# A change to a kernel

A Trainium2 kernel in raw Bass. Each change is traced through the code before it is run; then its result is given, and at the end why.

## The inputs

From the reference program:

~~~python
D_MODEL = 1024
BATCH = 1
SEQ = 512
DEPTH = 1
DEC_BATCH = 8
DEC_SEQ = 4
PAST_LEN = 256
PAGE_SIZE = 128
A_HEADS = 4
A_DQK = 128
A_DV = 256
A_CHUNK = 64
B_HEADS = 16
B_KV = 4
B_REP = B_HEADS // B_KV
B_HD = 64
CMP_BLOCK = 64
SEL_BLOCK = 64
N_SEL = 16
WINDOW = 512
SEL_QBLOCK = 64
WIN_QBLOCK = 128
P_HEADS = 8
P_NKEYS = 128
P_EXPERTS = P_NKEYS * P_NKEYS
P_DKEY = 256
P_DHALF = P_DKEY // 2
P_TOPK = 16
P_TBLOCK = 256
DN_ALPHA = (2.0 * DEPTH) ** 0.25
DN_BETA = (8.0 * DEPTH) ** -0.25
LN_EPS = 1e-5
NEG = -1e30
SPLIT_SIZES = (A_HEADS * A_DQK, A_HEADS * A_DQK, A_HEADS * A_DV, A_HEADS, A_HEADS, A_HEADS * A_DV,
               B_HEADS * B_HD, 2 * B_KV * B_HD, 2 * B_KV * B_HD, 2 * B_KV * B_HD, 3 * B_HEADS)
D_IN = sum(SPLIT_SIZES)
kernel_name = "hybrid_mlstm_nsa_peer_step"
~~~

The reference program's inputs, by name, type and shape:

~~~text
x_prompt: float32 [1, 512, 1024]
x_sample: float32 [8, 4, 1024]
cache_cmp_kv: float32 [20, 128, 2, 4, 64]
cache_slc_kv: float32 [20, 128, 2, 4, 64]
cache_win_kv: float32 [8, 256, 2, 4, 64]
state_C: float32 [8, 4, 128, 256]
state_n: float32 [8, 4, 128]
state_m: float32 [8, 4]
page_table: int32 [8, 2]
w_in: float32 [1024, 5688]
b_in: float32 [5688]
norm_a_g: float32 [1024]
nsa_pe: float32 [2, 64, 64]
nsa_w_cmp: float32 [2, 64, 64, 64]
w_br_a: float32 [1024, 1024]
w_br_b: float32 [1024, 1024]
w_merge: float32 [1024, 2048]
w_out: float32 [1024, 1024]
ln1_g: float32 [1024]
ln1_b: float32 [1024]
peer_wq: float32 [1024, 2048]
peer_keys: float32 [8, 2, 128, 128]
peer_u: float32 [16384, 1024]
peer_v: float32 [16384, 1024]
ln2_g: float32 [1024]
ln2_b: float32 [1024]
~~~

## The kernel

This version passes the check below. Parts that the changes do not touch are left out, as marked.

~~~python
import itertools
from contextlib import ExitStack
import numpy as np
import concourse.bass as bass
from concourse import mybir
ALU = mybir.AluOpType
ACT = mybir.ActivationFunctionType
AX = mybir.AxisListType
F32 = mybir.dt.float32
F32R = mybir.dt.float32r
I32 = mybir.dt.int32
U32 = mybir.dt.uint32
P = 128
D = 1024
DC = D // P
TP = 512
DB, DS = 8, 4
TS = DB * DS
T = TP + TS
ND = 3
TD = ND * 128
# ... lines 22 to 29 left out
BH, KV, REP, HD = 16, 4, 4, 64
# ... lines 31 to 56 left out
def place(nc):
# ... lines 58 to 70 left out
    s.bqT = at("bqT", 1280, [P, BH // 2, T])
# ... lines 72 to 102 left out
def stage_project(nc, s, io):
# ... lines 104 to 134 left out
    cmp0, ig_tile, k_last = TILES.index(("cmp", 0)), TILES.index(("ig", 0)), TILES.index(("k", 3))
    sem = Semaphores(nc)
    with ExitStack() as ctx:
# ... lines 138 to 162 left out
        def _(sp):
# ... lines 164 to 172 left out
            for g in range(3, NGROUPS):
                wait_used(sp, g - 3)
                load_w(g)
                if g == 4:
                    for i in range(3):
                        sp.dma_start(rbias[:, i, :], io.b_rows[i].partition_broadcast(P)).then_inc(r_in, 16)
# ... lines 179 to 390 left out
        def _(pool):
# ... lines 392 to 419 left out
            for k, (name, i) in enumerate(TILES):
# ... lines 421 to 444 left out
                elif (name, i) == ("bq", 7):
                    pool.wait_ge(dve_done, dve_units[unit_at[k] + 2])
                    pool.dma_start(io.bq_rows, s.bq_new[:, :, :]).then_inc(bq_out, 16)
# ... lines 448 to 468 left out
def stage_mlstm(nc, s, io):
# ... lines 470 to 482 left out
    mrow, brow = at("mrow", r4 + 8416, [AH, T]), at("brow", r4 + 8960, [AH, T])
    lfrow, arow = at("lfrow", r4 + 4128, [AH, T]), at("arow", r4 + 4672, [AH, T])
    keep, lift = at("keep_mask", r4 + 6080, [AH, T]), at("lift_mask", r4 + 7392, [AH, T])
    small = [r4 + 9504]
    def tiny(name, shape):
        off, size = small[0], int(np.prod(shape[1:]))
        small[0] += -(-size // 8) * 8
        return at(name, off, shape)
    an = tiny("an", [P, NT, AH])
    en = tiny("en", [P, NT, AH])
    wt = tiny("wt", [P, 4, AH])
    wsi = tiny("wsi", [P, 2, AH])
    ab = tiny("ab", [P, AH, DB])
    n0T = tiny("n0T", [P, DB, AH])
    nout = tiny("nout", [P, DB, AH])
    pn = tiny("pn", [P, AH])
    mv = tiny("mv", [P, AH, NT, 2])
    st6 = tiny("st6", [P, NT, 6])
    den = tiny("den", [P, AH, NT])
    rec = tiny("rec", [P, AH, NT])
    rstd = tiny("rstd", [P, AH, NT])
    nbias = tiny("nbias", [P, AH, NT])
    m0 = tiny("m0", [AH, DB])
    abr = tiny("abr", [AH, DB])
    wsl = tiny("wsl", [P, AH])
    n0 = at("n0", 1000, [DB * AH, DQK])
    nrow = at("nrow", 1128, [DB * AH, DQK])
    nds = at("nds", r4 + 9976, [P, DV + 1])
    pnrow = at("pnrow", r4 + 4128, [AH, DQK])
    gw_raw, gw_lo, gw_hi = s.gw_raw, s.gw_lo, s.gw_hi
    gst = at("gate_stage", 8704, [P, 2, T])
    GT = 2 * DC
    fill_at, filled = {}, 0
    for key, steps in ([("scan", 24), ("cols", 8)] +
                       [((h, k), n) for h in range(AH)
                        for k, n in (("c", 16), ("e3", 8), ("e2", 4), ("e1", 4), ("e0", 4), ("g", 4), ("u", 8), ("end", 8))]):
        fill_at[key] = (filled, filled + steps)
        filled += steps
    assert filled == 16 * GT
    sem = Semaphores(nc)
    with ExitStack() as ctx:
        f_abs, f_log, masks, lf_ready, m_ready, cols_psum, cols_read, an_ready, wt_ready = (
            sem("f_abs"), sem("f_log"), sem("seg_masks"), sem("lf_ready"), sem("m_ready"), sem("cols_psum"),
            sem("cols_read"), sem("an_ready"), sem("wt_ready"))
        m_bcast, dist_ready, weight_ready, scores, p_ready = (sem("m_bcast"), sem("dist_ready"), sem("weight_ready"),
                                                              sem("ml_scores"), sem("p_ready"))
        prep_ready, kws_done, kw_ready, c0_ready, c_psum, pc_ready, pn_done = (
            sem("prep_ready"), sem("kws_done"), sem("kw_ready"), sem("c0_ready"), sem("c_psum"), sem("pc_ready"),
            sem("pn_done"))
        out_psum, out_act, out_dve, upd_psum, upd_used, c_new = (sem("out_psum"), sem("out_act"), sem("out_dve"),
                                                                 sem("upd_psum"), sem("upd_used"), sem("c_new"))
        chain, var_ready, sqrt_done, scale_ready, norm_dve, norm_act = (sem("ml_chain"), sem("var_ready"), sem("sqrt_done"),
                                                                        sem("scale_ready"), sem("norm_dve"), sem("norm_act"))
        n_turned, n_copied, y_psum, y_done = sem("n_turned"), sem("n_copied"), sem("y_psum"), sem("y_done")
        table_in = sem("cmp_table_in")
        marks = sem("sample_marks")
# ... lines 539 to 546 stand in the diff
        score_at = [(2, 0), (3, 0), (4, 0), (4, 256)]
        update_bank = [0, 5, 2, 3]
        def done_tiles(key):
            return range(fill_at[key][0] // 16, fill_at[key][1] // 16)
        @block.sync
        def _(sp):
            def load_c(h):
                if h >= 2:
                    sp.wait_ge(c_sent[h % 2], 16)
                sp.dma_start(c0[:, h % 2, :, 0:DV], io.state_C[:, h].rearrange("b p v -> p b v")).then_inc(c_in[h % 2], 16)
            def load_w(n):
                sp.dma_start(gw_raw[:, n % 3, :, :].rearrange("p c a -> p (c a)"), io.merge_tiles[n]).then_inc(gw_in[n % 3], 16)
            sp.dma_start(m0[:, :], io.state_m.rearrange("b h -> h b"), allow_slow_non_contiguous=True).then_inc(m0_in, 16)
            sp.dma_start(n0[:, :], io.state_n.rearrange("b h d -> (b h) d")).then_inc(n0_in, 16)
            load_c(0)
            load_c(1)
            sp.dma_start(s.cmp_table[:, :], io.page_table.rearrange("b n -> (b n)").unsqueeze(0)).then_inc(table_in, 16)
            sp.dma_start(s.cmp_pe[:, :, :], io.pe_cols).then_inc(s.pe_in, 16)
            sp.wait_ge(table_in, 16)
            for n in range(GT):
                sp.wait_ge(g_evac, 2 * n + 2)
                sp.dma_start(io.gate_pre[n], gst[:, n % 2, :]).then_inc(g_sent[n % 2], 16)
                if n + 3 < GT:
                    sp.wait_ge(g_psum, 2 * n + 2)
                    load_w(n + 3)
                if n in (6, 10):
                    load_c(2 if n == 6 else 3)
                if n == 13:
                    sp.wait_ge(c_sent[0], 32)
                    for i in range(4):
# ... lines 577 to 583 stand in the diff
            for i in range(4, 8):
# ... lines 585 to 591 stand in the diff
                pool.wait_ge(gwh_done, n - 1)
                pool.tensor_tensor(gw_lo[:, n % 3, :, :], gw_raw[:, n % 3, :, :], gw_hi[:, n % 2, :, :].bitcast(F32),
                                   ALU.subtract).then_inc(gwl_done, 1)
            def prepare(h):
                if h:
                    pool.wait_ge(upd_psum, 2 * h)
                    pool.wait_ge(out_psum, 6 * (h - 1) + 1)
                pool.tensor_scalar(kws[:, :], s.kn[:, 4, h * DQK:(h + 1) * DQK], wsi[:, 0, h:h + 1], None, ALU.mult)\
                    .then_inc(kws_done, 1)
                pool.tensor_copy(qb[:, :].rearrange("p (b x) -> p b x", b=DB)[:, :, 0:DS],
                                 s.qT[:, h, TP:T].rearrange("p (b t) -> p b t", b=DB))
                pool.wait_ge(kws_done, h + 2)
                pool.tensor_tensor(kwb[:, :, :], kws[:, :].unsqueeze(1).broadcast_to([P, 2, DQK]),
                                   s.inside[:, 0, :].unsqueeze(2).broadcast_to([P, 2, DQK]), ALU.mult).then_inc(prep_ready, 1)
            pool.memset(keep[:, :], 1.0).then_inc(masks, 1)
            pool.memset(lift[:, :], 0.0).then_inc(masks, 1)
            pool.wait_ge(masks, 2)
            pool.memset(keep[:, TP:T:DS], 0.0)
            pool.memset(lift[:, TP:T:DS], -BIG).then_inc(masks, 1)
            pool.memset(qb[:, :], 0.0).then_inc(kws_done, 1)
            pool.wait_ge(kws_done, 1)
            flat = s.inside[:, :, :].rearrange("p r i -> p (r i)")
            pool.affine_select(out=s.inside[:, :, :], in_=s.ones[:, 0:8].rearrange("p (r i) -> p r i", r=4),
                               compare_op=ALU.is_ge, fill=0.0, base=0, pattern=[[-36, 4], [-16, 2]],
                               channel_multiplier=1).then_inc(marks, 1)
            pool.wait_ge(marks, 1)
            pool.affine_select(out=s.inside[:, :, :], in_=s.inside[:, :, :], compare_op=ALU.is_ge, fill=0.0, base=DS - 1,
                               pattern=[[36, 4], [16, 2]], channel_multiplier=-1).then_inc(marks, 1)
            pool.wait_ge(marks, 2)
            pool.tensor_tensor(flat[:, 0:4], flat[:, 0:4], flat[:, 4:8], ALU.add).then_inc(marks, 1)
            pool.wait_ge(marks, 3)
            pool.tensor_tensor(flat[:, 0:2], flat[:, 0:2], flat[:, 2:4], ALU.add).then_inc(marks, 1)
            pool.wait_ge(marks, 4)
            for n in done_tiles("scan"):
                low(n + 2)
            pool.wait_ge(cols_read, 1)
            pool.dma_start(io.p_m.rearrange("a h -> h a"), brow[:, TP - 1:TP], allow_slow_non_contiguous=True).then_inc(small_out, 16)
            pool.dma_start(io.s_m.rearrange("b h -> h b"),
                           brow[:, TP:T].rearrange("h (b t) -> h b t", b=DB)[:, :, DS - 1],
                           allow_slow_non_contiguous=True).then_inc(small_out, 16)
            prepare(0)
            for n in done_tiles("cols"):
                low(n + 2)
            for h in range(AH):
                for n in done_tiles((h, "c")):
                    if n + 2 < GT:
                        low(n + 2)
                pool.wait_ge(pc_ready, h + 1)
                pool.dma_start(io.p_C[0, h].rearrange("p (a b) -> p a b", a=4), s.kn[:, 0:4, h * DQK:h * DQK + 64]).then_inc(c_out, 16)
                for k in ("e3", "e2", "e1", "e0", "g", "u", "end"):
                    for n in done_tiles((h, k)):
                        if n + 2 < GT:
                            low(n + 2)
                pool.wait_ge(c_new, h + 1)
                pool.dma_start(io.s_C[:, h].rearrange("b p v -> p b v"), c0[:, h % 2, :, 0:DV]).then_inc(c_sent[h % 2], 16)
                if h + 1 < AH:
# ... lines 648 to 657 left out
        def _(pe):
            def fill(key):
                for step in range(*fill_at[key]):
# ... lines 661 to 664 left out
                    if dc == 0:
                        if n >= 2:
                            pe.wait_ge(gwl_done, n - 1)
                        if u:
                            pe.wait_ge(g_evac, u)
# ... lines 670 to 672 left out
                    if dc == DC - 1:
                        last.then_inc(g_psum, 1)
# ... lines 675 to 758 left out
            pe.wait_ge(g_evac, 2 * GT)
# ... lines 760 to 900 left out
        def _(act):
            def high(n):
                act.wait_ge(gw_in[n % 3], 16 * (n // 3 + 1))
                act.copy(gw_hi[:, n % 2, :, :], gw_raw[:, n % 3, :, :]).then_inc(gwh_done, 1)
            def gates(key):
                for u in range(fill_at[key][0] // 8, fill_at[key][1] // 8):
                    n, half = u // 2, u % 2
                    t0, nt = TSPLIT[half]
                    act.wait_ge(g_psum, u + 1)
                    if half == 0 and n >= 2:
                        act.wait_ge(g_sent[n % 2], 16 * (n // 2))
                    act.copy(gst[:, n % 2, t0:t0 + nt], ps[:, 1, 0:nt]).then_inc(g_evac, 1)
# ... lines 913 to 939 left out
                    act.wait_ge(out_psum, 6 * h + 2 + k)
                    act.copy(s.vn[:, j, h, :], ps[:, 6 + (k + 1) % 2, 0:DV + 1]).then_inc(out_act, 1)
                for k in ("g", "u", "end"):
                    gates((h, k))
            act.wait_ge(var_ready, 2)
            act.activation(rstd[:, :, 0:4], rstd[:, :, 0:4], ACT.Sqrt)
            act.activation(rstd[0:TS, :, 4], rstd[0:TS, :, 4], ACT.Sqrt).then_inc(sqrt_done, 1)
            act.wait_ge(scale_ready, 1)
            for j in range(NT):
                r = ROWS[j]
                for h in range(1, AH):
                    last = act.activation(normalised(j, h), s.vn[0:r, j, h, 0:DV], ACT.Identity, bias=nbias[0:r, h, j:j + 1],
                                          scale=rstd[0:r, h, j:j + 1])
                last.then_inc(norm_act, 1)
    sem.clear()
def place_attention(s):
    at = s.at
    s.ybT = at("ybT", 25728, [P, DC, T])
    s.kcB = at("kcB", 14144, [P, 16 + KV * 32])
    s.kcS = at("kcS", 30112, [HD, DB, KV, 4])
    s.vbd = at("vbd", 30240, [P, BH, HD])
    s.vcn = at("vcn", 31264, [8, 4, KV, HD])
    s.hm = at("hm", 32288, [P, BH])
    s.gden = at("gden", 32304, [P, NT, 48])
    s.att = a0 = 36992
    s.dist = at("dist", a0, [P, TP])
    s.bias = at("abias", a0 + 512, [P, 2, 2, TP])
    s.cdist = at("cdist", a0 + 5632, [P, 4, 8])
    s.valid = at("cvalid", a0 + 5664, [P, 4, 8])
    s.smp_k = [at("smp_k_slc", 9984, [P, 4, NPG, KV, PAGE]), at("smp_k_win", 18688, [P, 4, NPG, KV, PAGE])]
    s.smp_v = [at("smp_v_slc", 32544, [P, 4 * 2 * NPG, KV * HD]), at("smp_v_win", 47392, [P, 4 * 2 * NPG, KV * HD])]
    s.smp_bias = at("smp_bias", 51488, [P, PAST + TS])
    s.smp_newd = at("smp_newd", 51776, [P, 4, TS])
    s.smp_cbias = at("smp_cbias", 51904, [P, 8])
    s.smp_q = at("smp_q", 51912, [HD, 4, BH, 8])
    s.smp_qd = at("smp_qd", 52424, [P, 4, BH, 8])
    s.smp_table = at("smp_table", 52936, [1, DB * NPG], I32)
def stage_compress(nc, s, io):
    place_attention(s)
    at, a0 = s.at, s.att + 2560
    NPAGES, NB = DB * NPG, KV * 8
    LP = CB // 2
    xs, wc, pes, table = s.cmp_xs, s.cmp_w, s.cmp_pe, s.cmp_table
    vcT = at("vcT", a0 + 64, [HD, KV, REP, 8])
    vsT = at("vsT", a0 + 192, [HD, KV, DB, 4])
    pcol = at("pcol", a0 + 320, [P, 2])
    slope_row = s.slope_row = at("slope_row", 936, [P, BH])
    sbias, newd, cbias, qs, qd = s.smp_bias, s.smp_newd, s.smp_cbias, s.smp_q, s.smp_qd
    cols = at("cols_s", a0 + 352, [P, 16])
    icol = at("icol", a0 + 368, [P, 8], I32)
    tmp = at("stmp", a0 + 376, [P, BH])
    v1 = at("nv1", a0 + 392, [P, 4, TS])
    v2 = at("nv2", a0 + 520, [P, 4, TS])
    slope, t4, b2, nb2, t8 = (cols[:, i:i + 1] for i in range(5))
    sem = Semaphores(nc)
    with ExitStack() as ctx:
# ... lines 996 to 1001 stand in the diff
        @block.sync
        def _(sp):
            for i in range(8, 12):
# ... lines 1005 to 1010 stand in the diff
                               pattern=[[-8, BH]], channel_multiplier=1).then_inc(masks, 1)
            pool.wait_ge(masks, 1)
            pool.affine_select(out=s.hm[:, :], in_=s.hm[:, :], compare_op=ALU.is_ge, fill=0.0, base=7,
                               pattern=[[8, BH]], channel_multiplier=-1)
            for h in range(BH):
                last = pool.memset(slope_row[:, h:h + 1], -SLOPES[h])
            last.then_inc(masks, 1)
            pool.memset(s.kcB[:, :], 0.0)
            pool.memset(qd[:, :, :, :], 0.0).then_inc(blank, 1)
            pool.iota(icol[:, 0:1], pattern=[[0, 1]], base=0, channel_multiplier=1)
            pool.iota(sbias[:, 0:PAST], pattern=[[-1, PAST]], base=PAST, channel_multiplier=0,
                      allow_small_or_imprecise_dtypes=True)
            pool.iota(newd[:, :, :], pattern=[[8, 4], [-1, TS]], base=0, channel_multiplier=0,
                      allow_small_or_imprecise_dtypes=True)
            pool.iota(cbias[:, :], pattern=[[0, 2], [-CB, 4]], base=PAST - CB + 1, channel_multiplier=0,
                      allow_small_or_imprecise_dtypes=True).then_inc(made, 1)
            pool.iota(s.dist[:, :], pattern=[[-1, TP]], base=384, channel_multiplier=1,
                      allow_small_or_imprecise_dtypes=True)
            pool.iota(s.cdist[:, :, :], pattern=[[P, 4], [-CB, 8]], base=1 - CB, channel_multiplier=1,
                      allow_small_or_imprecise_dtypes=True).then_inc(dist_made, 1)
            pool.wait_ge(dist_made, 1)
            pool.affine_select(out=s.dist[:, :], in_=s.dist[:, :], compare_op=ALU.is_ge, fill=BIG, base=384,
                               pattern=[[-1, TP]], channel_multiplier=1).then_inc(dist_made, 1)
            pool.affine_select(out=s.valid[:, :, :], in_=s.ones[:, 0:32].rearrange("p (i n) -> p i n", i=4),
                               compare_op=ALU.is_ge, fill=0.0, base=1 - CB, pattern=[[P, 4], [-CB, 8]],
                               channel_multiplier=1)
            pool.affine_select(out=s.cdist[:, :, :], in_=s.cdist[:, :, :], compare_op=ALU.is_ge, fill=BIG, base=1 - CB,
                               pattern=[[P, 4], [-CB, 8]], channel_multiplier=1)
            pool.wait_ge(dist_made, 2)
            for p in range(2):
                for e in range(2):
                    pool.tensor_scalar(s.bias[:, p, e, :], s.dist[:, :], SLOPES[2 * p + e], None, ALU.mult)
        @block.tensor
        def _(pe):
            def blocks(prompt):
                for l in range(LP):
                    for kv in range(2):
                        half, bank = slice(HD * kv, HD * kv + HD), 2 * kv + prompt
                        out = ps[half, bank, 0:NB + 1] if prompt else ps[half, bank, 0:P]
                        x = s.cmpX[:, kv, l, :] if prompt else xs[:, :, kv, l, :]
                        last = pe.matmul(out, wc[:, kv, l, :], x, start=(l == 0), stop=(l == LP - 1))
                last.then_inc(sums, 1)
            for kv in range(2):
                pe.wait_ge(w_in[kv], 16)
            blocks(1)
            pe.wait_ge(page_in, 16 * NPAGES)
            blocks(0)
            pe.wait_ge(vrep_ready, 1)
            pe.transpose(ps[:, 7, 0:HD], vcT[:, :, :, :].rearrange("e g r n -> e (g r n)"), s.ident[0:HD, 0:HD])
            for j in range(4):
                for g in range(KV):
                    last = pe.transpose(ps[0:8, 4 + j // 2, ((j % 2) * KV + g) * HD:((j % 2) * KV + g + 1) * HD],
                                        vsT[:, g, 2 * j:2 * j + 2, :].rearrange("e b n -> e (b n)"), s.ident[0:HD, 0:HD])
            last.then_inc(v_psum, 1)
        @block.vector
        def _(dve):
            step = Count()
# ... lines 1068 to 1082 stand in the diff
            dve.tensor_scalar(icol[:, 2:3], icol[:, 0:1], 2, 1, ALU.logical_shift_right, ALU.bitwise_and)
            dve.tensor_scalar(icol[:, 3:4], icol[:, 0:1], 7, None, ALU.bitwise_and)
            link(dve.tensor_tensor(tmp[:, :], s.hm[:, :], slope_row[:, :], ALU.mult))
            dve.tensor_copy(t4, icol[:, 1:2])
            dve.tensor_copy(b2, icol[:, 2:3])
            dve.tensor_copy(t8, icol[:, 3:4])
            link(dve.tensor_reduce(slope, tmp[:, :], AX.X, ALU.add))
            dve.tensor_scalar(b2, b2, BIG, None, ALU.mult)
            link(dve.tensor_scalar(newd[:, :, :], newd[:, :, :], t8, None, ALU.add))
            link(dve.tensor_scalar(nb2, b2, -1.0, BIG, ALU.mult, ALU.add))
            x = sbias[:, 0:PAST]
            link(dve.tensor_scalar(x, x, t4, slope, ALU.add, ALU.mult))
            for wrong, c in ((b2, 0), (nb2, 1)):
                x = cbias[:, 4 * c:4 * c + 4]
                link(dve.tensor_scalar(x, x, t4, wrong, ALU.add, ALU.add))
                link(dve.tensor_scalar(x, x, slope, None, ALU.mult))
            dve.tensor_scalar(v1[:, :, :], newd[:, :, :], 0.0, BIG, ALU.is_lt, ALU.mult)
            link(dve.tensor_scalar(v2[:, :, :], newd[:, :, :], t4, BIG, ALU.is_gt, ALU.mult))
# ... lines 1101 to 1106 stand in the diff
            src = ps[0:HD, 1, 0:NB].rearrange("e (g n) -> e g n", g=KV)
            keys = s.kcB[:, 16:16 + KV * 32].rearrange("p (g x) -> p g x", x=32)
            link(dve.tensor_scalar(keys[0:HD, :, 0:8], src, pcol[0:HD, 0:1], None, ALU.add))
            dve.tensor_copy(keys[HD:P, :, 8:16], keys[0:HD, :, 0:8])
# ... lines 1111 to 1116 stand in the diff
                src = ps[half, 2 * kv, 0:P].rearrange("e (b h g n) -> e h b g n", b=DB, h=NPG, g=KV)
                for h in range(NPG):
                    dst = s.kcS[:, :, :, 2 * h:2 * h + 2] if kv == 0 else \
                        vsT[:, :, :, 2 * h:2 * h + 2].rearrange("e g b n -> e b g n")
                    last = dve.tensor_scalar(dst, src[:, h], pcol[half, kv:kv + 1], None, ALU.add)
            last.then_inc(vrep_ready, 1)
            dve.wait_ge(v_psum, 1)
            dve.tensor_copy(s.vbd[:, 0, :], ps[:, 7, 0:HD]).then_inc(v_read, 1)
        @block.scalar
        def _(act):
            for i in range(12, NPAGES):
                pg = act.value_load(table[0:1, i:i + 1], min_val=0, max_val=io.cache_cmp_T.shape[0] - 1)
                src = io.cache_cmp_T[bass.ds(pg, 1)].rearrange("o p kv x -> (o p) (kv x)")
                act.dma_start(xs[:, i, :, :, :].rearrange("p kv l x -> p (kv l x)"), src).then_inc(page_in, 16)
            act.wait_ge(v_psum, 1)
            for q in range(2):
                act.copy(s.vcn[:, 2 * q:2 * q + 2, :, :].rearrange("k j g e -> k (j g e)"), ps[0:8, 4 + q, :]).then_inc(v_read, 1)
    sem.clear()
def half_of(x, h):
    return x[HD * (h % 2):HD * (h % 2) + HD]
def place_merge(s):
    at = s.at
    s.mw_raw = at("m_raw", 47488, [P, 2, 2, DC, P])
    s.mw_lo = at("m_lo", 47488, [P, 2, 2, DC, P], F32R)
    s.mw_hi = [at("m_hi0", 18688, [P, 2, DC, P], F32R), at("m_hi1", 14336, [P, 2, DC, P], F32R)]
    s.y_raw = [s.yaT, s.ybT]
    s.y_lo = [at("m_yalo", 5632, [P, DC, T], F32R), at("m_yblo", 25728, [P, DC, T], F32R)]
    s.y_hi = [at("m_yahi", 32640, [P, DC, T], F32R), at("m_ybhi", 1280, [P, DC, T], F32R)]
    s.mT = at("mT", 36992, [P, DC, T])
    wo_at, hi_at = [[41344, 43392], [30080, 45440]], [[16384, 20736], [47488, 49536]]
    s.wo = [[at(f"wo{q}{c}", wo_at[q][c], [P, 4, 512]) for c in range(2)] for q in range(2)]
    s.wo_lo = [[at(f"wo_lo{q}{c}", wo_at[q][c], [P, 4, 512], F32R) for c in range(2)] for q in range(2)]
    s.wo_hi = [[at(f"wo_hi{q}{c}", hi_at[q][c], [P, 4, 512], F32R) for c in range(2)] for q in range(2)]
    s.mT_lo = at("mT_lo", 36992, [P, DC, T], F32R)
    s.mT_hi = [at(f"mT_hi{dc}", a, [P, T], F32R)
               for dc, a in enumerate([22784, 23328, 23872, 24416, 24960, 51584, 52128, 13248])]
def stage_attend(nc, s, io):
    place_merge(s)
    at, a0 = s.at, s.att
    EB = 4
    NP = BH // 2
    W = PAST + TS
    dist, bias, cdist, valid = s.dist, s.bias, s.cdist, s.valid
    pt = at("pt", a0 + 2560, [P, 2, 2, TP])
    pc = at("pc", a0 + 4608, [P, 4, BH, 8])
    pcT = at("pcT", a0 + 5120, [P, TP])
    csT = at("csT", a0 + 5120, [P, TP])
    cb = at("cbias", a0 + 5696, [P, 4, BH, 8])
    cm = at("cmax", a0 + 6208, [P, 4, BH])
    ex = at("ex", a0 + 6304, [P, EB, 2, TP])
    sel = at("sel", a0 + 5696, [TS, 4, BH, 8])
    pts = [at("pt_s0", a0 + 4608, [P, 2, 2, P]), at("pt_s1", a0 + 5696, [P, 2, 2, P])]
    os = at("o_s", 14080, [P, HD])
    mx, rs, rr = at("amx", 53024, [P, EB, 4]), at("ars", 53040, [P, EB, 4]), at("arr", 53056, [P, EB, 4])
    gd = at("gd", 53072, [P, 4, 4])
    tmp = at("gtmp", 53088, [P, 3, BH])
    qs, qd, sbias, newd, scbias = s.smp_q, s.smp_qd, s.smp_bias, s.smp_newd, s.smp_cbias
# ... lines 1174 to 1184 left out
    SMP_END = last_of[items.index(("s", 3))]
    Y_AT = [SMP_END + 4 + 2 * dc for dc in range(DC)]
    sem = Semaphores(nc)
    with ExitStack() as ctx:
# ... lines 1189 to 1194 left out
        blank, os_done, os_psum = sem("pts_blank"), sem("os_done"), sem("os_psum")
# ... lines 1196 to 1225 left out
        def _(pool):
# ... lines 1227 to 1237 left out
            for e in range(2):
                pool.memset(pts[e][:, :, :, :], 0.0).then_inc(blank, 1)
# ... lines 1240 to 1243 left out
        def _(pe):
            def scores(u):
# ... lines 1246 to 1249 left out
                if kind == "p":
                    for e in range(2):
                        last = pe.matmul(ps[:, b0 + e, 0:(i + 1) * P], half_of(s.bqT, e)[:, x, i * P:(i + 1) * P],
# ... lines 1253 to 1258 left out
                for g in range(KV):
                    rows = slice(32 * g, 32 * g + 32)
                    pe.matmul(ps[rows, b0, W:W + 8], qs[:, x, 4 * g:4 * g + 4, :].rearrange("d h t -> d (h t)"),
                              s.kcS[:, 2 * x:2 * x + 2, g, :], start=True, stop=True)
                for br in range(2):
                    for g in range(KV):
                        rows, q = slice(32 * g, 32 * g + 32), qd[:, x, 4 * g:4 * g + 4, :].rearrange("d h t -> d (h t)")
# ... lines 1266 to 1326 left out
            for r in range(2):
                for g in range(KV):
                    c = 32 * g + 16 * (1 - r)
                    last = pe.matmul(ps[32 * g:32 * g + 32, 7, :], s.kcB[:, c:c + 32], s.bqT[:, 2 * g + r, 0:TP],
# ... lines 1331 to 1362 left out
        def _(dve):
# ... lines 1364 to 1451 left out
            for u in range(NU):
# ... lines 1453 to 1471 left out
                if u in Y_AT:
                    dc = Y_AT.index(u)
# ... lines 1474 to 1480 left out
        def _(act):
# ... lines 1482 to 1497 left out
            def copy_turned(u):
# ... lines 1499 to 1508 left out
                if x == 0:
                    act.wait_ge(blank, 2)
# ... lines 1511 to 1531 left out
            for u in range(NU):
# ... lines 1533 to 1546 left out
                if u in Y_AT:
                    dc = Y_AT.index(u)
# ... lines 1549 to 1562 left out
    sem = Semaphores(nc)
# ... lines 1564 to 1682 left out
def stage_norm1(nc, s, io):
# ... lines 1684 to 1687 left out
    hr = at("hr", 34688, [P, 2, D])
    gb = at("ln1_gb", 26800, [P, 2, D])
# ... lines 1690 to 1698 left out
    sem = Semaphores(nc)
    with ExitStack() as ctx:
        x_in, gb_in, o_psum, o_read, chain, eps_done, sqrt_done = ([sem("n_x0"), sem("n_x1")], sem("n_gb"), sem("n_psum"),
# ... lines 1702 to 1709 left out
        SMP = TILE.index(4)
        N_DENSE = [sum(t < ND for t in TILE[:k]) for k in range(NT + 1)]
# ... lines 1712 to 1715 left out
        def _(sp):
# ... lines 1717 to 1719 left out
            sp.dma_start(gb[:, 0, :], io.ln1_g.partition_broadcast(P)).then_inc(gb_in, 16)
            sp.dma_start(gb[:, 1, :], io.ln1_b.partition_broadcast(P)).then_inc(gb_in, 16)
# ... lines 1722 to 1732 left out
        def _(pool):
            for k, t in enumerate(TILE):
# ... lines 1735 to 1740 left out
                pool.dma_start(io.h_rows[t * P:t * P + ROWS[t], :], hr[0:ROWS[t], k % 2, :]).then_inc(h_sent[k % 2], 16)
        @block.tensor
        def _(pe):
# ... lines 1744 to 1774 left out
            def turn(k):
                t = TILE[k]
                pe.wait_ge(h_ready, k + 1)
                for q in range(2):
                    n = 2 * k + q
                    if n >= 4:
                        pe.wait_ge(t_hi, n - 3)
                        if TILE[k - 2] < ND:
                            pe.wait_ge(t_lo, 2 * N_DENSE[k - 2] + q + 1)
                    for c in range(4):
                        last = pe.transpose(ps[:, 4 + n % 4, c * P:c * P + ROWS[t]],
                                            hr[0:ROWS[t], k % 2, (4 * q + c) * P:(4 * q + c + 1) * P],
# ... lines 1787 to 1809 left out
        def _(dve):
# ... lines 1811 to 1829 left out
            dve.wait_ge(gb_in, 32)
            for k, t in enumerate(TILE):
                r = ROWS[t]
                dve.wait_ge(x_in[k % 2], 16 * (k // 2 + 1))
                if k == SMP:
                    dve.wait_ge(row_done, 4)
                    dve.scalar_tensor_tensor(out=hr[0:r, k % 2, :], in0=xr[0:r, k % 2, :], scalar=DN_ALPHA, in1=hr[0:r, k % 2, :],
                                             op0=ALU.mult, op1=ALU.add).then_inc(o_read, 1)
                else:
# ... lines 1839 to 1842 left out
                    for q in range(2):
                        last = dve.scalar_tensor_tensor(out=hr[0:r, k % 2, q * 512:(q + 1) * 512],
# ... lines 1845 to 1848 left out
                norm_rows(dve, link, hr[0:r, k % 2, :], st, mv, rs, eps_done, sqrt_done, k, gb[:, 0, :], gb[:, 1, :], r)\
# ... lines 1850 to 1856 left out
        def _(act):
            def high(k):
                t = TILE[k]
                for q in range(2):
# ... lines 1861 to 1864 left out
                    if t < ND:
# ... lines 1866 to 1885 left out
            for g in range(4):
                act.copy(hr[0:TS, SMP % 2, 256 * g:256 * g + 256], ps[32 * g:32 * g + 32, 2 * (SMP % 2), 0:256]).then_inc(row_done, 1)
# ... lines 1888 to 1925 left out
def stage_peer(nc, s, io):
# ... lines 1927 to 1986 left out
    hs = at("h_s", 5040, [TS, D])
    gb = at("ln2_gb", 9648, [P, 2, D])
# ... lines 1989 to 1998 left out
    hr = at("h2", 944, [P, 3, D])
# ... lines 2000 to 2029 left out
    sem = Semaphores(nc)
    with ExitStack() as ctx:
# ... lines 2032 to 2042 left out
        oh_raw, oh_ready, g_psum, g_done = sem("onehots_raw"), sem("onehots"), sem("gt_psum"), sem("gt_done")
# ... lines 2044 to 2050 left out
        hs_in, gb_in = sem("hs_in"), sem("ln2_gb_in")
# ... lines 2052 to 2055 left out
        o_psum, y_psum, hr_in = sem("eo_psum"), sem("ey_psum"), sem("hr_in")
# ... lines 2057 to 2069 left out
        def _(sp):
# ... lines 2071 to 2085 left out
            sp.dma_start(h3_raw[:, :], io.h_rows[TD:TP, :]).then_inc(h3_in, 16)
            for p0 in range(0, P, TS):
                sp.dma_start(hp[p0:p0 + TS, :], io.h_rows[TP:T, :]).then_inc(hp_in, 16)
            for q in range(3, NQ // 2):
                sp.wait_ge(q_psum, 4 * (q - 2))
                sp.dma_start(ring[:, q % 3, :, :], io.peer_wq[:, q * QW:(q + 1) * QW].rearrange("(c p) n -> p c n", p=P))\
                  .then_inc(w_in[q % 3], 16)
            for n in range(2, UB):
                sp.wait_ge(q_psum, min(2 * (NQ - 4 + n + 1), 2 * NQ))
                load_u(n)
            for n in range(NCH):
                if n + UB < NCH:
                    sp.wait_ge(h_psum, n + 1)
                    load_u(n + UB)
                if n % 2:
                    c = n % GJ - 1
                    sp.wait_ge(gelu_done, n + 1)
                    sp.dma_start(io.gelus[n // GJ, :, c * TD:(c + 2) * TD], gas[:, n // 2 % 2, :, :].rearrange("p c t -> p (c t)"))\
                      .then_inc(ga_sent[n // 2 % 2], 16)
                for b, i in pieces(n):
                    if i == 0:
                        sp.wait_ge(g_done, QD * (b + 1))
                    gs = slice(NG // NPIECE * i, NG // NPIECE * (i + 1))
                    sp.dma_start(io.gates[gs, :, b * TB * GJ:(b + 1) * TB * GJ].rearrange("g p x -> p g x"),
                                 gbuf[b % 2][:, gs, :, :].rearrange("p g t j -> p g (t j)")).then_inc(g_sent[b % 2], 16)
                if n == PACK_AT + 2:
                    sp.wait_ge(h3_ready, 2)
                    sp.dma_start(hp[:, :], io.h_rows[TD:TP, :]).then_inc(h3_in, 16)
                if n in V0_AT:
                    if n == V0_AT[0]:
                        sp.wait_ge(topk_done, 1)
                    load_v_piece(0, V0_AT.index(n))
                if n == SL_AT:
                    for b in range(2):
                        sp.wait_ge(g_sent[b], 16 * NPIECE * (NTB // 2))
                    for c in range(2):
                        sp.wait_ge(ga_sent[c], 16)
                    load_gates(0)
                    load_gelus(0)
                if n in V1_AT:
                    load_v_piece(1, V1_AT.index(n))
                if n == NCH - 4:
                    load_gates(1)
                    for c in range(2):
                        sp.wait_ge(ga_sent[c], 16 * 2)
                    load_gelus(1)
            def load_inputs(g):
                sp.wait_ge(turned, g - 1)
                load_gates(g)
                sp.wait_ge(w_mul, g - 1)
                for c in range(2):
                    sp.wait_ge(ga_sent[c], 16 * (g + 1))
                load_gelus(g)
            load_inputs(2)
            for g in range(2, NG):
                if g + 1 < NG:
# ... lines 2142 to 2157 stand in the diff
            sp.wait_ge(y_ready, 2)
            sp.dma_start(io.y_prompt[0, TD:TP, :], y3[:, :]).then_inc(y_sent, 16)
            for t in range(ND):
                sp.wait_ge(y_ready, t + 3)
                sp.dma_start(io.y_prompt[0, t * P:(t + 1) * P, :], hr[:, t, :]).then_inc(y_sent, 16)
            sp.wait_ge(y_sent, 16 * NT)
        @block.gpsimd
        def _(pool):
            pool.iota(i16[:, :], pattern=[[1, TOPK]], base=0, channel_multiplier=0,
                      allow_small_or_imprecise_dtypes=True).then_inc(iotas, 1)
            pool.iota(i128[:, :], pattern=[[1, PK]], base=0, channel_multiplier=0,
                      allow_small_or_imprecise_dtypes=True).then_inc(iotas, 1)
            def gather(i):
                if i == 0:
                    pool.wait_ge(idx_ready, 1)
                if i == 4:
                    pool.wait_ge(h3_ready, 1)
                if i == EARLY:
                    pool.wait_ge(q_psum, 2 * NQ)
                    pool.wait_ge(sc_psum, 4 * NT)
                if i == HALF3:
                    pool.wait_ge(idx_ready, 3)
                if i >= 5:
                    pool.wait_ge(rows_done, i - 4)
                row, landed, _ = row_place(i)
                c = column(i)
                pool.indirect_dma_start(out=row[:, :], out_offset=None, in_=io.peer_u if i < U_END else io.peer_v,
                                        in_offset=bass.IndirectOffsetOnAxis(ap=sidx[:, c:c + 1], axis=0))\
                    .then_inc(landed, 16)
            def low(n):
                pool.wait_ge(uh_done, n + 1)
                pool.tensor_tensor(u_lo[n % UB][:, :, :], u_raw[n % UB][:, :, :], u_hi[:, n % UH, :, :].bitcast(F32),
                                   ALU.subtract).then_inc(ul_done, 1)
            fetches = itertools.count()
            def fetch(k):
                for _ in range(k):
                    gather(next(fetches))
            for x in range(2, NQ):
                pool.wait_ge(qh_done, x - 1)
                pool.tensor_tensor(wq_lo[:, x % 2, :, :], ring[:, (x // 2) % 3, :, (x % 2) * P:(x % 2 + 1) * P],
                                   wq_hi[:, x % 2, :, :].bitcast(F32), ALU.subtract).then_inc(ql_done, 1)
                if x >= NQ - 3:
                    fetch(2)
            low(0)
            low(1)
            fetch(1)
            for n in range(2, NCH):
                low(n)
                fetch(EARLY_AT.get(n, 0))
                for i in rows_due(n + ROW_LEAD):
                    gather(i)
            for n in range(NCH + ROW_LEAD, 2 * NCH):
                for i in rows_due(n):
                    gather(i)
        @block.tensor
        def _(pe):
# ... lines 2214 to 2248 left out
            def gate_table(q):
# ... lines 2250 to 2255 left out
                last.then_inc(g_psum, 1)
# ... lines 2257 to 2296 left out
            for n in range(NCH):
# ... lines 2298 to 2301 left out
                for t in range(ND):
# ... lines 2303 to 2306 left out
            for g in range(NG):
# ... lines 2308 to 2320 left out
                for t in range(ND):
# ... lines 2322 to 2325 left out
        def _(act):
# ... lines 2327 to 2342 left out
            def gate_copy(q):
                b = q // QD
                act.wait_ge(g_psum, q + 1)
# ... lines 2346 to 2412 left out
            for n in range(NCH):
# ... lines 2414 to 2428 left out
                for t in range(ND):
# ... lines 2430 to 2445 left out
                if n == W_AT:
                    act.wait_ge(g_psum, NQD)
# ... lines 2448 to 2466 left out
            for t in range(ND):
# ... lines 2468 to 2470 left out
        def _(dve):
# ... lines 2472 to 2530 left out
            def rank(grp, t):
                dve.wait_ge(sc_done, NT * grp + ORDER.index(t) + 1)
                top_two(dve, link, *ranked(grp, t))
            def rank_pack():
                dve.wait_ge(sc_done, NT * 3 + ORDER.index(PACK) + 1)
# ... lines 2536 to 2553 left out
            def one_hots(q):
                if q >= OHS:
                    dve.wait_ge(g_psum, q - OHS + 1)
# ... lines 2557 to 2597 left out
            def add_rows(t):
                for q in range(2):
                    last = dve.scalar_tensor_tensor(out=hr[:, t, q * 512:(q + 1) * 512],
                                                    in0=hr[:, t, q * 512:(q + 1) * 512], scalar=DN_ALPHA,
# ... lines 2602 to 2608 left out
            def norm_last(y, n, r):
                dve.scalar_tensor_tensor(out=y, in0=y, scalar=mv[0:r, 0:1], in1=gb[0:r, 0, :], op0=ALU.subtract, op1=ALU.mult)
                dve.wait_ge(sqrt_done, n)
                link(dve.reciprocal(rs[0:r, 1:2], rs[0:r, 0:1]))
                dve.scalar_tensor_tensor(out=y, in0=y, scalar=rs[0:r, 1:2], in1=gb[0:r, 1, :], op0=ALU.mult, op1=ALU.add)\
# ... lines 2614 to 2668 left out
            for n in range(R_AT[0], NCH):
                ahead, due = quads(n + 1), len(rows_due(n))
                for t in range(ND):
                    if ahead and ahead[0] == t * NQD // ND:
# ... lines 2673 to 2679 left out
                for t in (1, 2):
# ... lines 2681 to 2686 left out
                    if n == n0 + 9:
                        dve.wait_ge(sc_done, NT * 2 + ORDER.index(t) + 1)
# ... lines 2689 to 2691 left out
                    if n == n0 + 12:
                        dve.wait_ge(sc_done, NT * 3 + ORDER.index(t) + 1)
# ... lines 2694 to 2734 left out
            for n in range(NCH):
# ... lines 2736 to 2747 left out
                if n == YS_AT:
                    dve.wait_ge(f_psum, 1)
                    dve.wait_ge(hs_in, 16)
                    for q in range(2):
                        last = dve.scalar_tensor_tensor(out=hs[:, q * 512:(q + 1) * 512], in0=hs[:, q * 512:(q + 1) * 512],
                                                        scalar=DN_ALPHA, in1=ps[0:TS, 6 + q, :], op0=ALU.mult, op1=ALU.add)
                    link(last)
                    norm_stats(hs, TS)
                if n == YS_AT + 3:
                    dve.wait_ge(gb_in, 32)
                    norm_last(hs[:, :], 1, TS)
# ... lines 2759 to 2763 left out
            dve.wait_ge(hr_in, 16 * ND)
            for t in range(ND):
                dve.wait_ge(y_psum, t + 1)
                add_rows(t)
                norm_stats(hr[:, t, :], P)
                norm_last(hr[:, t, :], t + 3, P)
# ... lines 2770 to 2777 left out
def program(nc, tensors):
    io = Names()
    io.x_prompt = tensors["x_prompt"]
    io.x_sample = tensors["x_sample"]
    io.cache_slc_kT = tensors["cache_slc_kT"]
    io.cache_slc_v = tensors["cache_slc_v"]
    io.cache_win_kv = tensors["cache_win_kv"]
    io.state_C = tensors["state_C"]
    io.state_n = tensors["state_n"]
    io.state_m = tensors["state_m"]
    io.page_table = tensors["page_table"]
    io.branch_tiles = tensors["branch_tiles"]
    io.merge_tiles = tensors["merge_tiles"]
    io.w_out = tensors["w_out"]
    io.ln1_g = tensors["ln1_g"]
    io.ln1_b = tensors["ln1_b"]
    io.peer_wq = tensors["peer_wq"]
    io.peer_keysT = tensors["peer_keys"]
    io.peer_u = tensors["peer_u"]
    io.peer_uT = tensors["peer_uT"]
    io.peer_v = tensors["peer_v"]
    io.ln2_g = tensors["ln2_g"]
    io.ln2_b = tensors["ln2_b"]
    io.y_prompt = tensors["y_prompt"]
    io.y_sample = tensors["y_sample"]
    io.p_C = tensors["p_C"]
    io.p_n = tensors["p_n"]
    io.p_m = tensors["p_m"]
    io.s_C = tensors["s_C"]
    io.s_n = tensors["s_n"]
    io.s_m = tensors["s_m"]
    io.x_T = tensors["x_T"]
    io.w_tiles = tensors["w_tiles"]
    io.b_cols = tensors["b_cols"]
    io.b_rows = tensors["b_rows"]
    io.g_cols = tensors["g_cols"]
    io.pe_cols = tensors["pe_cols"]
    io.w_cmp = tensors["w_cmp"]
    io.cache_cmp_T = tensors["cache_cmp_T"]
    io.cache_win_kT = tensors["cache_win_kT"]
    io.cmp_T = tensors["cmp_T"]
    io.slc_kT = tensors["slc_kT"]
    io.slc_v = tensors["slc_v"]
    io.win_kT = tensors["win_kT"]
    io.win_v = tensors["win_v"]
    io.s_win_kT = tensors["s_win_kT"]
    io.s_win_v = tensors["s_win_v"]
    s = place(nc)
    io.bq_rows = nc.dram_tensor("bq_rows", (P, BH // 2, T), F32, kind="Internal").ap()
    io.gate_pre = nc.dram_tensor("gate_pre", (2 * DC, P, T), F32, kind="Internal").ap()
    io.h_rows = nc.dram_tensor("h_rows", (T, D), F32, kind="Internal").ap()
    io.gates = nc.dram_tensor("gate_tables", (NG, P, TD * GJ), F32, kind="Internal").ap()
    io.gelus = nc.dram_tensor("hidden_gelu", (NG, P, GJ * TD), F32, kind="Internal").ap()
    with ExitStack() as ctx:
# ... lines 2832 to 2836 left out
        s.page_in = ctx.enter_context(nc.semaphore("page_in"))
# ... lines 2838 to 2858 left out
        to = np.r_[0:AH, 32:32 + AH, GATE_ROW:NIG] if name == "ig" else np.arange(P)
# ... lines 2860 to 2905 left out
~~~

## The check

Each version is built for the chip and then run in the instruction-level simulator with its race detector on. The run must end, and the outputs must be finite and agree with the reference within bounds. A version can fail by a data race, a semaphore race, a deadlock, NaN or inf, wrong values, a read of memory that it has not written, or a refusal by the build. The simulator fills memory that was never written with NaN and refuses most reads of bytes that still belong to an earlier tile. The race detector takes semaphore waits and drains, with what follows from them, as order. Queue order serves between TensorE's matmuls and transposes, except in the row-tile case below; on another engine it does not order a compute instruction's write after an earlier compute instruction's read, whatever the distance. It also counts as data races, when nothing orders them, two engines on one PSUM bank and 32-partition quadrant, reads included; two matmuls from different row tiles of one tiling mode into one bank and quadrant; and two Pool instructions in which different Q7 cores both read or both write the same 16 partitions, the cores being counted from each operand's start partition. A wait on an engine's compute instruction covers its earlier compute instructions. Most reads of SBUF or PSUM bytes last written under another tensor's name are refused, padding included.

## Change 1, to the kernel above

~~~diff
--- before.py
+++ after.py
@@ -539,8 +539,7 @@
         m0_in, n0_in, small_out, c_out = sem("m0_in"), sem("n0_in"), sem("small_out"), sem("c_out")
         c_in, c_sent = [sem("c_in0"), sem("c_in1")], [sem("c_sent0"), sem("c_sent1")]
         gw_in = s.gw_in
-        gwh_done, gwl_done, g_psum, g_evac, bq_in = (sem("gw_high"), sem("gw_low"), sem("gate_psum"), sem("gate_evac"),
-                                                     sem("bq_in"))
+        gwh_done, gwl_done, g_psum, g_evac = sem("gw_high"), sem("gw_low"), sem("gate_psum"), sem("gate_evac")
         g_sent = [sem("g_sent0"), sem("g_sent1")]
         ps = ctx.enter_context(nc.psum_tensor("ps_m", [P, 8, 512], F32))
         block = ctx.enter_context(nc.Block())
@@ -577,7 +576,6 @@
                         pg = sp.value_load(s.cmp_table[0:1, i:i + 1], min_val=0, max_val=io.cache_cmp_T.shape[0] - 1)
                         src = io.cache_cmp_T[bass.ds(pg, 1)].rearrange("o p kv x -> (o p) (kv x)")
                         sp.dma_start(s.cmp_xs[:, i, :, :, :].rearrange("p kv l x -> p (kv l x)"), src).then_inc(s.page_in, 16)
-            sp.dma_start(s.bqT[:, :, :], io.bq_rows).then_inc(bq_in, 16)
             for kv in range(2):
                 sp.dma_start(s.cmp_w[:, kv, :, :], io.w_cmp[kv]).then_inc(s.cw_in[kv], 16)
             sp.wait_ge(c_sent[1], 32)
@@ -585,7 +583,6 @@
                 pg = sp.value_load(s.cmp_table[0:1, i:i + 1], min_val=0, max_val=io.cache_cmp_T.shape[0] - 1)
                 src = io.cache_cmp_T[bass.ds(pg, 1)].rearrange("o p kv x -> (o p) (kv x)")
                 sp.dma_start(s.cmp_xs[:, i, :, :, :].rearrange("p kv l x -> p (kv l x)"), src).then_inc(s.page_in, 16)
-            sp.wait_ge(bq_in, 16)
         @block.gpsimd
         def _(pool):
             def low(n):
@@ -996,6 +993,7 @@
         page_in, w_in = s.page_in, s.cw_in
         sums, v_psum, v_read, chain, masks = (sem("cmp_sums"), sem("vc_psum"), sem("vc_read"),
                                                         sem("cmp_chain"), sem("cmp_masks"))
+        bq_in = sem("bq_in")
         vrep_ready, made, blank, dist_made = sem("vrep_ready"), sem("s_made"), sem("s_blank"), sem("dist_made")
         ps = ctx.enter_context(nc.psum_tensor("ps_c", [P, 8, 512], F32))
         block = ctx.enter_context(nc.Block())
@@ -1005,6 +1003,8 @@
                 pg = sp.value_load(table[0:1, i:i + 1], min_val=0, max_val=io.cache_cmp_T.shape[0] - 1)
                 src = io.cache_cmp_T[bass.ds(pg, 1)].rearrange("o p kv x -> (o p) (kv x)")
                 sp.dma_start(xs[:, i, :, :, :].rearrange("p kv l x -> p (kv l x)"), src).then_inc(page_in, 16)
+            sp.wait_ge(page_in, 16 * 8)
+            sp.dma_start(s.bqT[:, :, :], io.bq_rows).then_inc(bq_in, 16)
         @block.gpsimd
         def _(pool):
             pool.affine_select(out=s.hm[:, :], in_=s.ones[:, 0:BH], compare_op=ALU.is_ge, fill=0.0, base=0,
@@ -1068,15 +1068,6 @@
             def link(ins):
                 ins.then_inc(chain, 1)
                 dve.wait_ge(chain, step.add())
-            for e in range(2):
-                dve.tensor_scalar(qs[:, :, :, :].rearrange("d j (q e) t -> d e q j t", e=2)[:, e],
-                                  s.bqT[HD * e:HD * (e + 1), :, TP:T].rearrange("d q (j t) -> d q j t", j=4), -1.0, None, ALU.mult)
-            dve.wait_ge(blank, 1)
-            for b in range(2):
-                for e in range(2):
-                    dve.tensor_scalar(qd[HD * b:HD * (b + 1), :, :, 4 * b:4 * b + 4].rearrange("d j (q e) t -> d e q j t", e=2)[:, e],
-                                      s.bqT[HD * e:HD * (e + 1), :, TP:T].rearrange("d q (j b t) -> d b q j t", j=4, b=2)[:, b],
-                                      -1.0, None, ALU.mult)
             dve.wait_ge(made, 1)
             dve.wait_ge(masks, 2)
             dve.tensor_scalar(icol[:, 1:2], icol[:, 0:1], 3, None, ALU.bitwise_and)
@@ -1101,6 +1092,7 @@
             link(dve.tensor_tensor(newd[:, :, :], newd[:, :, :], v1[:, :, :], ALU.add))
             link(dve.tensor_tensor(newd[:, :, :], newd[:, :, :], v2[:, :, :], ALU.add))
             link(dve.tensor_scalar(newd[:, :, :], newd[:, :, :], slope, None, ALU.mult))
+            dve.wait_ge(blank, 1)
             dve.wait_ge(sums, 1)
             dve.tensor_copy(pcol[0:HD, 0:1], ps[0:HD, 1, NB:NB + 1])
             link(dve.tensor_copy(pcol[HD:P, 1:2], ps[HD:P, 3, NB:NB + 1]))
@@ -1111,6 +1103,15 @@
             src = ps[HD:P, 3, 0:NB].rearrange("e (g n) -> e g n", g=KV)
             for r in range(REP):
                 dve.tensor_scalar(vcT[:, :, r, :], src, pcol[HD:P, 1:2], None, ALU.add)
+            dve.wait_ge(bq_in, 16)
+            for e in range(2):
+                dve.tensor_scalar(qs[:, :, :, :].rearrange("d j (q e) t -> d e q j t", e=2)[:, e],
+                                  s.bqT[HD * e:HD * (e + 1), :, TP:T].rearrange("d q (j t) -> d q j t", j=4), -1.0, None, ALU.mult)
+            for b in range(2):
+                for e in range(2):
+                    dve.tensor_scalar(qd[HD * b:HD * (b + 1), :, :, 4 * b:4 * b + 4].rearrange("d j (q e) t -> d e q j t", e=2)[:, e],
+                                      s.bqT[HD * e:HD * (e + 1), :, TP:T].rearrange("d q (j b t) -> d b q j t", j=4, b=2)[:, b],
+                                      -1.0, None, ALU.mult)
             dve.wait_ge(sums, 2)
             for kv in range(2):
                 half = slice(HD * kv, HD * kv + HD)
@@ -2142,16 +2143,18 @@
                     load_inputs(g + 1)
                 sp.wait_ge(o_psum, GJ * (g - 1))
                 load_v(g)
-                if g == 6:
+                if g == 5:
+                    sp.dma_start(hs[:, :], io.h_rows[TP:T, :]).then_inc(hs_in, 16)
+                if g in (6, 8):
                     for c in range(2):
                         sp.wait_ge(ga_sent[c], 16 * NG)
-                    sp.dma_start(hs[:, :], io.h_rows[TP:T, :]).then_inc(hs_in, 16)
-                    sp.dma_start(gb[:, 0, :], io.ln2_g.partition_broadcast(P)).then_inc(gb_in, 16)
-                    sp.dma_start(gb[:, 1, :], io.ln2_b.partition_broadcast(P)).then_inc(gb_in, 16)
+                    src = io.ln2_g if g == 6 else io.ln2_b
+                    sp.dma_start(gb[:, (g - 6) // 2, :], src.partition_broadcast(P)).then_inc(gb_in, 16)
+                if g in (11, 16, 20):
+                    t = (11, 16, 20).index(g)
                     sp.wait_ge(s.h_sent[0], 48)
                     sp.wait_ge(s.h_sent[1], 32)
-                    for t in range(ND):
-                        sp.dma_start(hr[:, t, :], io.h_rows[t * P:(t + 1) * P, :]).then_inc(hr_in, 16)
+                    sp.dma_start(hr[:, t, :], io.h_rows[t * P:(t + 1) * P, :]).then_inc(hr_in, 16)
                 if g == 14:
                     sp.wait_ge(y_ready, 1)
                     sp.dma_start(io.y_sample.rearrange("b t d -> (b t) d"), hs[:, :]).then_inc(y_sent, 16)
~~~

### Trace

1. The diff, hunk by hunk.
- mlstm semaphores: `bq_in` is dropped.
- mlstm SP: the load of `s.bqT` from `io.bq_rows` is removed, and so is `sp.wait_ge(bq_in, 16)` at the end.
- compress semaphores: a local `bq_in` is added.
- compress SP: after pages 8 to 11 come `sp.wait_ge(page_in, 16 * 8)` and the `s.bqT` load with `bq_in` += 16.
- compress DVE: the block writing `qs` and `qd` from `s.bqT` moves from the start to after the `vcT` writes, behind `bq_in` 16. `blank` is awaited just before `sums` 1.
- peer SP: the `hs` load moves from g = 6 to g = 5, ahead of the `ga_sent` wait. The two `gb` loads split over g = 6 and 8, and the three `hr` loads over g = 11, 16 and 20.

2. Bytes of `bqT`. `at("bqT", 1280, [P, BH // 2, T])` is 8 * 544 = 4352 words, 1280 to 5632. Could the later load land on something live in compress? The earlier version already held `bqT` across that whole stage, so whatever compress places cannot use those words. Anything of mlstm there has longer to finish than before. The name is still `bqT`. The source `io.bq_rows` is written in stage_project with `bq_out`; the wait on `bq_out` is in left-out lines, and the read only moves later. Closed.

3. Readers of `bqT`. In compress only the moved DVE block reads it among the printed lines, and it now follows `dve.wait_ge(bq_in, 16)`. One DMA increments this `bq_in`, by 16, so 16 means all of it landed. stage_attend's PE reads `s.bqT` in the next stage; DVE has by then waited for the load, so `sem.clear()` at the end of compress also finds it complete. Closed.

4. `blank`. Pool runs `pool.memset(s.kcB[:, :], 0.0)`, then the `qd` memset with `.then_inc(blank, 1)`. DVE's first write to `kcB` is `keys[0:HD, :, 0:8]`, after `sums` 1, and the moved `dve.wait_ge(blank, 1)` stands just above that. A wait on a Pool compute instruction covers its earlier compute instructions, so both memsets are ordered before the `kcB` and `qd` writes. The DVE lines that now run before `blank` write `icol`, `tmp`, `cols`, `newd`, `sbias`, `cbias`, `v1` and `v2`. They need `made` and `masks`, both still awaited. Closed.

5. The moved block's neighbours. `qs` and `qd` are read in stage_attend. In compress nothing printed reads them. The two `e` writes of `qs` take alternate heads; the four writes of `qd` take disjoint halves and heads. The later `.then_inc(vrep_ready, 1)` is on a later DVE instruction and also covers the `vcT` writes, as before. The sources start at partition 0 or 64 with one tensor input each, so the two-SBUF-input quadrant hazard does not arise. Closed.

6. The new wait `sp.wait_ge(page_in, 16 * 8)`. Who increments `page_in`?
- mlstm SP at n = 13: pages 0 to 3.
- mlstm SP after the loop: `for i in range(4, 8)`, pages 4 to 7.
- compress SP: `for i in range(8, 12)`, pages 8 to 11.
- compress ACT: `for i in range(12, NPAGES)`, pages 12 to 15.

PE waits `16 * NPAGES`, and `cmp_table` holds DB * NPG entries with `smp_k` shaped by NPG; with PAST 256 and pages of 128, NPG is 2 and NPAGES is 16, so PE waits for 256. At 256 every increment has arrived, so only one set can meet it.

7. Can 128 be met by different increments? At SP's wait, pages 0 to 11 have been issued by SP, 192 in all, and ACT may have issued up to 64 more. No printed line waits on `page_in` before this one; mlstm's SP ends by issuing pages 4 to 7. The semaphore lives in `s.page_in`, made at program level, so the stage boundary's `sem.clear()` does not touch it. The 128 can therefore be made of pages 0 to 7, or of parts of 0 to 11, or of some of those with ACT's 12 to 15.

8. Does queue order narrow this? The Trainium skill's DMA page says completion is not FIFO per issuing engine, and that two DMAs in flight sharing one semaphore let a wait pass on the later one's early engine increments. It recommends one semaphore per in-flight slot. Here up to 16 DMAs of two queues share the semaphore and the threshold is half the total. Is it possible that pages 0 to 7 are already known to have landed at the stage boundary? Earlier SP ended mlstm with `bq_in` 16, which did not cover pages 4 to 7, issued after the `bqT` load, and even that is gone. Nothing printed drains those DMAs. Pages 8 to 15 are issued without waiting for 4 to 7: between them stand only `value_load` reads and the block boundary. So the wait is a semaphore race by the check's own terms, though no data depends on it and it is only pacing.

9. Contrast with other partial thresholds on DMA semaphores. `c_sent[0]` 32 counts two stores of one slot, the second following the reload of that slot. `ga_sent[c]` 16*(g+1) counts stores from one half of `gas`, whose reuse is presumably ordered by waits in left-out lines. Others are split by slot (`gw_in[n % 3]`, `w_in[q % 3]`) or waited for in full (`gb_in` 32, `hr_in` 16 * ND). The new wait has no such serialisation.

10. Peer `hs` at g = 5. `hs` is 5040 to 6064. The wait before it is `o_psum` GJ * 4, and `load_inputs(6)` has waited `ga_sent` 16 * 7, no longer 16 * NG. Does `gas`, or another buffer of the first phase, lie on those words? Its placement is left out, so this stays undecided. The source `io.h_rows[TP:T, :]` was read for `hs` earlier too without a new `h_sent` wait on SP ahead of it, and `hp` reads the same rows early.

11. Peer `gb` and `hr`. `gb` halves take indices 0 and 1 at g = 6 and 8; both keep the `ga_sent` 16 * NG wait. `hr` index t is 0, 1, 2 at g = 11, 16, 20, all later than before and after g = 6's wait. All counts total as before: `gb_in` 32, `hr_in` 48. Could `gb` at g = 8 lock against DVE's `YS_AT + 3`? SP at g = 14 still needs `y_ready` 1; `YS_AT` is left out, so no cycle can be shown.

12. Weighing. The relocated `bqT` load and the DVE block are ordered. The `hs` move is undecided and comes in a later stage. The fault met first is `sp.wait_ge(page_in, 16 * 8)` in compress: a half-total threshold on a semaphore that DMAs in flight on two queues increment without order, present on every schedule. The forecast is a semaphore race there.

Verdict before the run: it fails with a semaphore race (chance of passing: 9 in 100).

### Result

The version failed with a semaphore race.

~~~text
SemaphoreRace: SP (I-5095) waits for semaphore $113 page_in >= 128, which can be met by SP (I-3131) (incremented it to 80), SP (I-3145) (incremented it to 96), SP (I-3159) (incremented it to 112), SP (I-3173) (incremented it to 128) and also by Activation (I-5396) (incremented it to 208), SP (I-5079) (incremented it to 224), Activation (I-5410) (incremented it to 240), SP (I-5093) (incremented it to 256): on hardware the wait may pass after either.
~~~

## Trying a fix

Steps 6 to 8 found this fault: in `sp.wait_ge(page_in, 16 * 8)`, SP I-5095's 128 can be met by SP I-3173 or by SP I-5079 or I-5093 and Activation I-5396 or I-5410. Waiting for all `NPAGES` loads leaves one set of increments and keeps the pacing.

~~~diff
--- before.py
+++ after.py
@@ -1004,5 +1004,5 @@
                 src = io.cache_cmp_T[bass.ds(pg, 1)].rearrange("o p kv x -> (o p) (kv x)")
                 sp.dma_start(xs[:, i, :, :, :].rearrange("p kv l x -> p (kv l x)"), src).then_inc(page_in, 16)
-            sp.wait_ge(page_in, 16 * 8)
+            sp.wait_ge(page_in, 16 * NPAGES)
             sp.dma_start(s.bqT[:, :, :], io.bq_rows).then_inc(bq_in, 16)
         @block.gpsimd
~~~

The count 256 is the total of all sixteen page loads, the same count PE awaits, so no other increment can stand in. Activation issues its four loads without a printed wait, so no cycle arises, and DVE still finds `bq_in` at 16. The main risk is the `hs` load at g = 5, now ahead of the full `ga_sent` wait: left-out placements may put a live buffer on words 5040 to 6064. That tempers the chance. Chance of passing: 77 in 100.

The patched version passed the check.

The run confirms that 256 has one set of increments, and that the whole version passes; it was not run on a chip. The patch cures the fault but adds more order than needed. "keeps the pacing" is false: the change waited for eight loads' worth, the patch for sixteen. It gives up the overlap of the `bqT` load with the last page loads. The `hs` move passed but was not tested alone.

## Why change 1 failed

The check's rule decides: an increment that a wait did not count but that could stand in for a counted one is safe only when ordered after the wait or after the increments counted. Pages 8 to 15 are neither. Before the change the printed waits on `page_in` were PE's alone, for the full total, and the `bqT` load had its own semaphore. On a chip an early pass would only start that load sooner, so likely only the checker objects.

The trace in hindsight. The cause was reached. Step 7 decided it by listing who can bring `page_in` to 128, and step 8 tested queue order. NPAGES of 16 in step 6 agrees with the message's final count. Step 9's "presumably" about `gas` and step 10's undecided `hs` placement rested on left-out lines. The patched version keeps the `hs`, `gb` and `hr` moves, so the doubts in steps 10 and 11 are settled for the checker only.

To carry over. When a change adds a wait for part of a DMA semaphore's total, list every DMA on any queue that increments it, whether issued before or after the wait begins; unless the later ones are ordered after that wait or after the increments it counts, the threshold identifies none of them, even if the wait is only for pacing.
